# A change to a kernel

A Trainium2 kernel in raw Bass. Each change is traced through the code before it is run; then its result is given, and at the end why.

## The inputs

From the reference program:

~~~python
D_MODEL = 2048
BATCH = 1
SEQ = 256
DEPTH = 1
N_MEM = 256
N_MIXERS = 2
EXPAND = 2
INNER = EXPAND * D_MODEL
XA_HEADS = 4
XA_WIDTH = INNER // 4
XA_DIM = XA_WIDTH // XA_HEADS
MIX_WIDTH = INNER - XA_WIDTH
DN_HEAD_DIM = 128
DN_V_HEADS = MIX_WIDTH // DN_HEAD_DIM
DN_QK_HEADS = DN_V_HEADS // 2
DN_QK_WIDTH = DN_QK_HEADS * DN_HEAD_DIM
DN_CONV = 4
DN_CHUNK = 64
DN_MIX_COLS = 2 * DN_QK_WIDTH + MIX_WIDTH + 2 * DN_V_HEADS
DN_PROJ = DN_MIX_COLS + XA_WIDTH + INNER
SB_HEAD_DIM = 128
SB_HEADS = MIX_WIDTH // SB_HEAD_DIM
SB_BLOCK = 128
SB_MIX_COLS = 3 * MIX_WIDTH
SB_PROJ = SB_MIX_COLS + XA_WIDTH + INNER
EPS = 1e-6
D_MIX = D_MODEL
D_POOL = D_MIX // 2
POOL_WINDOWS = (2, 4, 8, 16)
N_POOL_GROUPS = len(POOL_WINDOWS)
POOL_GROUP = D_POOL // N_POOL_GROUPS
D_ATTN = D_MIX - D_POOL
N_HEADS = 8
HEAD_DIM = D_ATTN // N_HEADS
IDX_HEADS = 16
IDX_DIM = 64
INDEXER_SCALE = (IDX_HEADS * IDX_DIM) ** -0.5
MAX_TOPK = 256
Q_BLOCK = 128
N_BUCKETS = 32
MAX_DISTANCE = 128
def setup_inputs(seed=0):
    out = dict(first_inputs(seed))
    for name, value in second_inputs(seed + 1).items():
        if name != "x":
            out[name + "_2"] = value
    return out
def setup_inputs(seed=0):
    import zlib
    import numpy as np
    out = dict(_drawn_inputs(seed))
    spreads = {}
    factors = {'mem_norm_g': 8.0,
     'xa_q_norm_g': 8.0,
     'xa_k_norm_g': 8.0,
     'dn_out_norm_g': 3.756,
     'ln2_b_2': 2.79}
    for name, (base, spread) in spreads.items():
        noise = np.random.default_rng([zlib.crc32(name.encode()), seed]).standard_normal(out[name].shape)
        drawn = base * np.exp(spread * noise) if base else spread * noise
        out[name] = __import__('jax').numpy.asarray(drawn.astype(out[name].dtype))
    for name, factor in factors.items():
        out[name] = (out[name] * factor).astype(out[name].dtype)
    return out
~~~

## The kernel

This version passes the check below. Parts that the changes do not touch are left out, as marked.

~~~python
import math
from contextlib import ExitStack
from itertools import chain
import numpy as np
import concourse.bass as bass
from concourse import mybir
F = mybir.dt.float32
R = mybir.dt.float32r
U32 = mybir.dt.uint32
ALU = mybir.AluOpType
ACT = mybir.ActivationFunctionType
AX = mybir.AxisListType
KB = 256
NRAW = 3
ALPHA = 2.0 ** 0.25
# ... lines 16 to 70 left out
KV, AB_, XQ_, QK_, VZ, WO, KIWI, QI_, KQ, V2, PU, WO2, WQ, PEER = (
# ... lines 72 to 74 left out
SECOND = (WQ + 1,)
# ... lines 76 to 118 left out
    def step(self, ins):
        self.n += 1
        ins.then_inc(self.mine, 1)
        return self.n
    def own(self, n=None):
        self.wait_ge(self.mine, n or self.n)
# ... lines 125 to 132 left out
class Plan:
# ... lines 134 to 138 left out
    def unit(self, n, per=12, later=None):
        for h in range(2):
            if later is None:
# ... lines 142 to 245 left out
    def vz(self, st):
        for n, (kind, i) in enumerate(FILLS):
# ... lines 248 to 255 left out
            else:
                st["z"].add(i)
# ... lines 258 to 278 left out
    def group(self, g, st):
# ... lines 280 to 310 left out
        st["y"].add(g)
    def gates(self, st):
        for i in range(32):
            if i not in st["p"] and i in st["z"] and (i >= 24 or i // 2 in st["y"]):
                st["p"].add(i)
# ... lines 316 to 511 left out
    def run(self):
# ... lines 513 to 523 left out
        for m in range(16):
            drain(self.unit(WO + 2 * m))
            drain(self.unit(WO + 2 * m + 1))
            do("x1_out", m)
        do("bias_load")
        drain(self.units(KIWI, 1, "ki_out"))
# ... lines 530 to 552 left out
        for m in range(16):
            for _ in self.unit(WO2 + m):
# ... lines 555 to 560 left out
        do("prep", 2 * WQ)
# ... lines 562 to 568 left out
        drain(self.pair(WQ))
        do("qe_out", 0)
        do("qe_out", 1)
        for i in range(2, 16):
            for n, _ in enumerate(self.unit(WQ + i)):
# ... lines 574 to 591 left out
CHAINS = {
# ... lines 593 to 595 left out
    "residual": (("x1", 16), ("r1", 16)),
# ... lines 597 to 625 left out
def build(nc, D, out, scratch):
    ctx = ExitStack()
    with ctx:
        def sb(name, shape, dt):
            return ctx.enter_context(nc.sbuf_tensor(name, shape, dt))
        S = Sems(nc, ctx)
# ... lines 632 to 636 left out
        WH = sb("WH", [128, 4, 1024], R)
        WL = sb("WL", [128, 4, 1024], R)
        PS = ctx.enter_context(nc.psum_tensor("PS", [128, 8, 512], F))
# ... lines 640 to 656 left out
        def r(kb, n):
            return view(kb, n, R)
# ... lines 659 to 671 left out
        def k3(ap):
            return ap.rearrange("p (k t) -> p k t", t=256)
        def tile(ap, i, n=1):
            return ap[:, i * 256:(i + n) * 256]
# ... lines 676 to 730 left out
        def sq_tile(i):
            if i < 5:
                return f(107 + i, 256)
            if i < 13:
                return f(72 + i - 5, 256)
            if i < 17:
                return f(60 + i - 13, 256)
            return f(100 + i - 17, 256)
        def z_tile(i):
            if i < 8:
                return tile(f(80, 2048), i)
            if i < 10:
                return tile(f(130, 512), i - 8)
            return tile(KT if i % 2 else QT, (i - 10) // 2)
        def dn_bank(g):
            return 2 + 3 * (g % 2), 3 + 3 * (g % 2), 4 + 3 * (g % 2)
        def dn(g, name):
            k = ("T", "U", "BT", "kb", "bv", "kdc", "dT", "qd", "X", "US").index(name)
            return f(108 + 2 * ((k - 3) % 10) if g % 2 else 88 + 2 * k, 512)
        def dn_u(g):
            return dn(g, "US")[:, 0:256]
        def dn_s(g):
            return dn(g, "US")[:, 256:512]
        def dn_late(g):
            return C("eye")[:, 256 * (g % 2):256 * (g % 2) + 256]
        RN_EARLY, RN_LATE = KEEP[:, 24:48], vec[:, VEC["dtb"][0]:VEC["dtb"][0] + 24]
        NI = 96
        IV_KK, IV_E, IV_TMP, IV_STG = f(94, 4096), f(110, 3072), f(78, 512), f(88, 1536)
        IV_GC, IV_BE, IV_GB = f(77, 64)[0:NI, :], f(77.25, 64)[0:NI, :], f(76, 256)[0:48, :]
        IV_U, IV_T = f(94, 2048), f(102, 2048)
        BEN = f(77.5, 48)
        EPSQ = vec[:, VEC["alog"][0]:VEC["alog"][0] + 24]
        iv_kk = IV_KK[0:NI, :].rearrange("p (r c) -> p r c", c=64)
        iv_e = IV_E[0:NI, :].rearrange("p (b j r) -> p b j r", b=3, j=32)
        iv_u = IV_U[0:NI, :].rearrange("p (s c r) -> p s c r", s=2, c=32)
        iv_t = IV_T[0:NI, :].rearrange("p (s r c) -> p s r c", s=2, r=32)
        iv_rows = ((0, 0), (32, 32), (0, 32))
        def iv_spread(ap, axis):
            return ap.unsqueeze(axis).broadcast_to([NI, 32, 32])
        def dn_block(g, name, row, col_):
            return c4(dn(g, name))[row:row + 32, :, col_:col_ + 32]
        def by_chunk(ap, h):
            return ap.rearrange("(g h i) k -> h g i k", h=2, i=4)[h]
        def gc_rows(g):
            return bass.AP(scratch["gb"].tensor, scratch["gb"].offset + 512 * g, [[0, 128], [1, 512]])
        def t_sem(g):
            return f"ld_t{g % 2}" if g >= 2 else f"ld_first_t{g}"
        def u_sem(g):
            return f"ld_u{g % 2}" if g >= 2 else f"ld_first_u{g}"
        def load_t(e, g, c):
            t = scratch["it"][8 * g:8 * g + 8].rearrange("(i c) (s r k) -> c s r i k", c=2, s=2, r=32)
            for b in range(2):
                o = 64 * c + 32 * b
                e.dma_start(dn_block(g, "T", o, o), t[c, b]).then_inc(S[t_sem(g)], 16)
        def load_bt(e, g, c):
            m = scratch["im"][8 * g:8 * g + 8].rearrange("(i c) (r k) -> c r i k", c=2, r=32)
            e.dma_start(dn_block(g, "BT", 64 * c, 64 * c + 32), m[c]).then_inc(S[t_sem(g)], 16)
        def load_u(e, g, c):
            u = scratch["iu"][8 * g:8 * g + 8].rearrange("(i c) (s r k) -> c s r i k", c=2, s=2, r=32)
            for b in range(2):
                o = 64 * c + 32 * b
                e.dma_start(dn_block(g, "U", o, o), u[c, b]).then_inc(S[u_sem(g)], 16)
        def load_gates(e, g):
            e.dma_start(dn(g, "qd"), gc_rows(g)).then_inc(S[u_sem(g)], 16)
        def by_head(ap):
            return ap.rearrange("p (t g h) -> p t g h", t=2, h=2)
        def per_group(ap):
            return ap.rearrange("p (g t) -> p t g", t=2).unsqueeze(3).broadcast_to([128, 2, 12, 2])
        def by_half(ap):
            return ap.rearrange("p (h t c) -> p h t c", h=2, t=2)
        def gate_of(ap, g):
            x = ap.rearrange("p (t g h) -> p g h t", t=2, h=2)[:, g, :, :]
            return x.unsqueeze(3).broadcast_to([128, 2, 2, 128])
        def col(ap, g, i):
            o = (i % 2) * 24 + 2 * g + i // 2
# ... lines 806 to 812 stand in the diff
            src = f(80, 2048) if zs[0] < 8 else f(130, 512) if zs[0] == 8 else KT if zs[0] % 2 else QT
            k0 = zs[0] if zs[0] < 8 else 0 if zs[0] == 8 else (zs[0] - 10) // 2
            Y_SRC.append((tile(src, k0, len(zs)), tile(YH, o, len(zs)), tile(YL, o, len(zs))))
            o += len(zs)
        Y3, W3 = k3(YH), k3(YL)
        X1, X1H, X1L = f(32, 4096), r(48, 4096), r(64, 4096)
        QI, KK, QQ = f(0, 2048), f(9, 2048), f(17, 2048)
        KI = [f(8, 256), f(139, 256)]
        WI = f(25, 32).rearrange("p (a h) -> p a h", a=2)
        MX8 = f(25.5, 8)
        SC, WK, MM = f(26, 512), f(28, 512), f(30, 512)
# ... lines 824 to 830 stand in the diff
        V2T = [f(136, 256), f(137, 256)]
        AW_P = [f(0, 256), f(1, 256)]
        AW_ST = [f(2, 8), f(3, 8)]
        def pt_tile(h):
            return f(120 + 1.5 * h, 384) if h < 5 else f(104 + 1.5 * (h - 5), 384)
        INV = f(136, 1024)
        PING = [f(26, 256), f(28, 256)]
        PW = f(88, 2048).rearrange("p (g d) -> p g d", g=8)
        CM, MU, RS, MR = f(80, 256), f(81, 256), f(82, 256), f(83, 256)
        CM_PART, DEV_PART, SQ_PART, SQ4 = f(88, 512), f(90, 512), f(94, 512), f(84, 1024)
        H2 = r(0, 8192)
        H2H, H2L = H2[:, 0:4096], H2[:, 4096:8192]
        H2_X = H2.rearrange("p (s k t) -> p s k t", s=2, t=256)
        STG = f(104, 4096).rearrange("p (a d) -> p a d", a=2)
        SUB = f(92, 256).rearrange("p (s k) -> p s k", s=2)
        HF = f(60, 4096)
        ST = f(124, 4096).rearrange("p (a s h k) -> p a s h k", a=2, s=2, h=8)
        CAND, WRK = f(32, 2048), f(40, 2048)
        VAL, IDX, IDF = f(48, 512), f(50, 512).bitcast(U32), f(52, 512)
        val = VAL.rearrange("p (q k) -> p q k", k=16)
        idx = IDX.rearrange("p (q k) -> p q k", k=16)
        BST, POS = f(54, 128), f(54.5, 128).bitcast(U32)
        POA, POB = f(55, 128), f(55.5, 128)
        PUA = f(56, 128).bitcast(U32)
        SEL = f(56.5, 128)
        I1T, I2T, GTT = f(57, 256), f(58, 256), f(59, 256)
        CC = f(76, 64 * ND)
        C3 = CC.rearrange("p (j t) -> p j t", t=ND)
        ACC = f(60, 4096)
        O1 = f(32, 2048).rearrange("p (b k i) -> p b k i", b=4, k=4)
        O2 = f(40, 2048).rearrange("p (b k i) -> p b k i", b=4, k=4)
        CT = r(44, 2 * 448)
        RAW4 = f(32, 2048)
        C5 = CC.rearrange("p (b q j t) -> p b j q t", b=4, j=16, t=4)
        UZ, GT, UX = (con[:, o:o + 2 * ND] for o in (320, 832, 1216))
        SPILL = con[:, 1216:1728], con[:, 320:832]
        XS = f(49, 2048)
        GB = [f(124, 2048), f(132, 2048)]
        NGT = con[:, 128:128 + ND]
        EXPERT = C("causal")
        EI, EG, DOT = keep[:, 0:64].bitcast(U32), keep[:, 64:128], keep[:, 128:192]
        STAT = keep[:, 192:224]
        HN, LG, LB = f(0, 4096), f(16, 2048), f(24, 2048)
        def stat(i, n=1):
            return STAT[:, i:i + n]
        OUT = [ACC[:, 0:2048], XS]
        U_BANK = (0, 1, 7)
        def uz_of(j):
            return UZ[:, (j % 2) * ND:(j % 2) * ND + ND]
        def ux_of(j):
            return UX[:, (j % 2) * ND:(j % 2) * ND + ND]
        def gt_of(j):
            return GT[:, (j % 2) * ND:(j % 2) * ND + ND]
        def c_row(half, j, tokens=slice(0, ND)):
            return C5[:, j // 16, j % 16, :, :] if half else C3[:, j, tokens]
        def like(half, ap):
            return ap.rearrange("p (q t) -> p q t", t=4) if half else ap
        def ct_of(c):
            o = 448 * c
            return CT[:, o:o + ND], CT[:, o + ND:o + 2 * ND], CT[:, o + 2 * ND:o + 448]
        def ct_last(c):
            return CT[:, 448 * c + ND + 128:448 * c + 448]
        def crossed(w):
            w.wait_ge(*at("ca_value", 8))
            w.wait_ge(*at("xa", 8))
            w.wait_ge(*at("ca_exp", 8))
            w.wait_ge(*at("ca_pt", 8))
        def sync_program(e):
            s = Lane(e)
            def load(n):
                if n >= NUNIT:
                    return
                if n == WIDE:
                    s.wait_ge(*at("g_mm", NQ))
                elif n >= NRAW:
# ... lines 906 to 952 left out
        def tensor_program(e):
            p = Lane(e)
            def mm(o, l, x, start, stop):
                return e.matmul(o, l, x, start=start, stop=stop)
            def tr(o, i):
                return e.transpose(o, i, C("ident"))
            def add_up(bank, c, x, start=True, stop=True):
                return mm(PS[:, bank, c:c + 64], x, C("ones")[:, 0:64], start, stop)
# ... lines 961 to 968 left out
            def feed(n):
                hx, mx, yx = (k3(HH), k3(HL)), (k3(MH), k3(ML)), (Y3, W3)
                x1, x2, h2 = (k3(X1H), k3(X1L)), (k3(XH2), k3(XL2)), (k3(H2H), k3(H2L))
# ... lines 972 to 999 left out
                if n < WO:
# ... lines 1001 to 1010 left out
                if n < KIWI:
                    m, second = divmod(n - WO, 2)
                    if m < 2:
                        p.wait_ge(*at("z", 31 + m))
                    else:
                        p.wait_ge(*at("x1", m - 1))
                    o = 16 * second
                    return Y3[:, o:o + 16, :], W3[:, o:o + 16, :], m % 2, not second, bool(second)
                if n == KIWI:
                    p.wait_ge(*at("x1_lo", 16))
                    return *x1, 0, True, True
                if n < KQ:
                    i = n - QI_
                    if i < 2:
                        p.wait_ge(*at("x1", 16))
                        if i == 0:
                            p.wait_ge(*at("ki", 1))
                    else:
                        p.wait_ge(*at("qi", i - 1))
                    return *x1, i % 2, True, True
                if n < V2:
                    i = n - KQ
                    if i < 2:
                        p.wait_ge(*at("qi", 7 + i))
                    else:
                        p.wait_ge(*at("kq", i - 1))
                    return *x1, i % 2, True, True
                if n < PU:
                    i = n - V2
                    if i < 2:
                        p.wait_ge(*at("kq", 15 + i))
                    else:
                        p.wait_ge(*at("v2", i - 1))
                    return *x1, i % 2, True, True
                if n < WO2:
                    i = n - PU
                    if i < 2:
                        p.wait_ge(*at("v2", 7 + i))
                    else:
                        p.wait_ge(*at("pu", i - 1))
                    return *x1, i % 2, True, True
                if n < WQ:
                    i = n - WO2
                    p.wait_ge(*at("att_lo", 8))
                    if i < 2:
                        p.wait_ge(*at("pu", 7 + i))
                    else:
                        p.wait_ge(*at("r1", i - 1))
                    return *x2, i % 2, True, True
                if n < PEER:
                    i = n - WQ
                    if i < 2:
                        p.wait_ge(*at("r1", 15 + i))
                    else:
                        p.wait_ge(*at("qe", i - 1))
                    return *h2, i % 2, True, True
                half, j = divmod(n - PEER, 128)
                if half == 0 and j < 3:
                    p.wait_ge(*at("qe", 15 + min(j, 1)))
                    if j == 2:
                        p.wait_ge(*at("h_out", 8))
                elif half == 0:
                    p.wait_ge(*gelu_of(j - 3))
                elif j < 3:
                    p.wait_ge(*at("acc_a" if j else "acc_v", (1, 1, 4)[j]))
                else:
                    p.wait_ge(*at("u_sum", j - 2))
                return None, None, U_BANK[j % 3], True, True
            def arrived(n, x):
                if n == 0:
                    p.wait_ge(*at("n_lo", x + 1))
                elif n == WO:
                    p.wait_ge(*at("y_lo", AT_CHUNK[x] + 1))
                elif n == WO + 1:
                    p.wait_ge(*at("y_lo", AT_CHUNK[16 + x] + 1))
                elif n == WO2:
                    if x < 8:
                        p.wait_ge(*at("pm_lo", 6 - 2 * (x // 2) + x % 2 + 1))
                    else:
                        p.wait_ge(*at("att_lo", x - 7))
# ... lines 1091 to 1096 stand in the diff
                XH, XL, bank, start, stop = now[n % 2]
                k = (n % 2) * 2 + h
                for kt in range(part * per // 3, (part + 1) * per // 3):
                    x = 8 * h + kt
                    wh = WH[:, k, kt * 128:kt * 128 + 128]
                    wl = WL[:, k, kt * 128:kt * 128 + 128]
                    arrived(n, x)
                    if plain(n):
                        p.wait_ge(*landed(n))
                        t = mm(PS[:, bank, 0:ND], raw_of(n)[:, x * 128:x * 128 + 128], HF[:, x * 256:x * 256 + ND],
                               x == 0, x == 15)
                        continue
                    p.wait_ge(*at("lo", split(2 * n + h)))
                    if n >= PEER:
                        both = H2_X[:, :, x, 0:ND]
                        if x % 2 == 0:
                            mm(PS[:, bank, 0:2 * ND], wh, both, x == 0, False)
                            mm(PS[:, bank, 0:ND], wl, both[:, 0, :], False, False)
# ... lines 1115 to 1120 stand in the diff
                    t = mm(PS[:, bank, 0:256], wl, XH[:, x, :], False, stop and x == 15)
                if kt == 7 and (n not in SECOND or h == 1):
                    t.then_inc(S["used"], 2 if n in SECOND else 1)
            def warm(count):
                p.wait_ge(*at("pm_lo", 8))
                for _ in range(count):
                    mm(PS[:, 7, :], XH2[:, 0:128], XH2[:, 0:512], True, True)
            def hn_sum(which):
                p.wait_ge(*at("hn_square", HN_N[which]))
                p.wait_ge(*at("n_lo", 32))
                if which == "q":
                    p.wait_ge(*at("keep", 1))
                for h in range(4):
                    for t in range(2):
                        for i in range(2):
                            m = add_up(2, 2 * h + t, tile(SQ, 2 * h + i)[:, tok(t)], i == 0, i == 1)
                m.then_inc(S["hn_sum"], 1)
            def hn_spread(which):
                p.wait_ge(*at("hn_rec", HN_N[which]))
                if which == "q":
                    p.wait_ge(*at("hn", 1))
                st = HN_ST[which]
                for h in range(4):
                    for t in range(2):
                        o = 256 * (h % 2) + 128 * t
                        m = spread(PS[:, 6 + h // 2, o:o + 128], st[:, 2 * h + t:2 * h + t + 1], C("ident"))
                m.then_inc(S["hn_spread"], 1)
            def mv_turn(i):
                b = i % 2
                p.wait_ge(*at("mv", i + 1))
                if i >= 2:
                    p.wait_ge(*at("mv_out", i - 1))
                tr(PS[:, 4 + b, 0:128], MVT[b][:, 0:128])
                tr(PS[:, 4 + b, 128:256], MVT[b][:, 128:256]).then_inc(S["mv_turn"], 1)
            def sg_turn():
                p.wait_ge(*at("ab", 1))
                p.wait_ge(*at("n_lo", 32))
                tr(PS[:, 2, 0:128], AB[:, 0:128])
                tr(PS[:, 2, 128:256], AB[:, 128:256]).then_inc(S["sg_turn"], 1)
            def sg_sum():
                p.wait_ge(*at("sg_g", 1))
                for t in range(2):
                    g = sm(5)[:, t * 24:t * 24 + 24]
                    mm(PS[:, 2, t * 24:t * 24 + 24], C("tri"), g, True, True)
                    mm(PS[:, 2, 48 + t * 24:72 + t * 24], C("blk"), g, True, True)
                    for n in range(2):
                        o = 96 + (2 * t + n) * 24
                        m = spread(PS[:, 2, o:o + 24], C("chunk")[:, n:n + 1], g)
                m.then_inc(S["sg_sum"], 1)
            def ca_score(h, t):
                it = 2 * h + t
                p.wait_ge(*at("hn", 2))
                if it >= 2:
                    p.wait_ge(*at("ca_exp", it - 1))
                for i in range(2):
                    m = mm(PS[:, 2 + it % 2, 0:256], tile(XQ, 2 * h + i)[:, tok(t)], tile(MK, 2 * h + i), i == 0, i == 1)
                m.then_inc(S["ca_score"], 1)
            def ca_turn(h, t):
                it = 2 * h + t
                b = 4 + it % 2
                p.wait_ge(*at("ca_p", it + 1))
                p.wait_ge(*at("mv_out", 7 + it % 2))
                if it >= 2:
                    p.wait_ge(*at("ca_pt", it - 1))
                tr(PS[:, b, 0:128], CA_P[it % 2][:, 0:128])
                tr(PS[:, b, 128:256], CA_P[it % 2][:, 128:256]).then_inc(S["ca_turn"], 1)
            def ca_value(h):
                p.wait_ge(*at("ca_pt", 2 * h + 2))
                p.wait_ge(*at("mv_out", 8))
                for i in range(2):
                    if h:
                        p.wait_ge(*at("xa", 2 * h - 1 + i))
                    for m in range(2):
                        o = (2 * h + i) * 128
# ... lines 1195 to 1401 left out
            def stat_(m):
# ... lines 1403 to 1410 left out
                mm(PS[:, 2, 0:256], C("ones"), tile(X1, m), m == 12, m == 15)
# ... lines 1412 to 1478 left out
            def vm(half, j, n, h):
# ... lines 1480 to 1485 left out
                for d in range(2):
                    wh, wl = WH[:, k, d * 512:d * 512 + 512], WL[:, k, d * 512:d * 512 + 512]
                    o = PS[:, 4 + 2 * h + d, :]
                    mm(o, ct_last(c), wh, start, False)
                    m = mm(o, ct_last(c), wl, False, stop)
                if half and j == 63:
                    m.then_inc(S["v_last"], 1)
                for d in range(2):
                    wh, wl = WH[:, k, d * 512:d * 512 + 512], WL[:, k, d * 512:d * 512 + 512]
                    o = PS[:, 2 * h + d, :]
                    mm(o, ch[:, 0:128], wh, start, False)
                    mm(o, ch[:, 0:128], wl, False, False)
                    m = mm(o, cl[:, 0:128], wh, False, stop)
# ... lines 1499 to 1511 left out
        def vector_program(e):
            v = Lane(e, S["dve_own"])
            tt, ts, copy, recip = e.tensor_tensor, e.tensor_scalar, e.tensor_copy, e.reciprocal
            def stt(o, a, s, b, op0, op1):
                return e.scalar_tensor_tensor(out=o, in0=a, scalar=s, in1=b, op0=op0, op1=op1)
# ... lines 1517 to 1531 left out
            def m_split(kt):
                v.wait_ge(*at("n_hi", kt + 1))
                stt(tile(ML, kt), tile(MT, kt), vc("mem_g", kt), tile(MH, kt).bitcast(F), ALU.mult,
                    ALU.subtract).then_inc(S["n_lo"], 1)
            def n_add(first, c):
# ... lines 1537 to 1539 left out
                if c == 0:
                    v.step(tt(o, x[:, 0:512], x[:, 512:1024], ALU.add))
                    return
                v.step(tt(o, o, x[:, 0:512], ALU.add))
                v.own()
                t = tt(o, o, x[:, 512:1024], ALU.add)
# ... lines 1546 to 1549 left out
            def add_pairs(o, x, first):
                pairs = [x[:, i:i + 512] for i in range(0, x.shape[1], 512)]
                if first:
                    t = tt(o, pairs[0], pairs[1], ALU.add)
                    pairs = pairs[2:]
                for y in pairs:
                    if first or y is not pairs[0]:
                        v.step(t)
                    v.own()
                    t = tt(o, o, y, ALU.add)
# ... lines 1560 to 1563 left out
            def n_scale(c):
                v.own()
                tt(k3(quarter(TMP, c)), k3(quarter(XT, c)), bc(N_RT[False], 4), ALU.mult).then_inc(S["n_scaled"], 1)
            def n_split(kt):
                v.wait_ge(*at("n_hi", kt + 17))
                stt(tile(HL, kt), tile(TMP, kt), vc("norm_g", kt), tile(HH, kt).bitcast(F), ALU.mult,
# ... lines 1570 to 1583 left out
            def hn_apply(which):
                v.wait_ge(*at("hn_spread", HN_N[which]))
                x = HN_X[which]
                for h in range(4):
                    for i in range(2):
                        o = 256 * (h % 2)
                        t = stt(tile(x, 2 * h + i), tile(x, 2 * h + i), vc(HN_GAIN[which], i),
# ... lines 1591 to 1596 left out
            def sg_pre():
# ... lines 1598 to 1602 left out
                x = v.step(tt(two(sm(0)), two(sm(0)), bc(vc("dtb", 0, 24), 2), ALU.add))
# ... lines 1604 to 1609 left out
            def sg_exp():
                v.own()
                v.wait_ge(*at("sg_act", 4))
                v.step(tt(sm(3), sm(3), sm(2), ALU.add))
# ... lines 1614 to 1617 left out
                v.step(one(sm(6), sm(4), 1.0, ALU.add))
# ... lines 1619 to 1656 left out
            def conv(k, widx, bank, n):
                tmp = CONV[k % 2]
                v.wait_ge(*at("tap", k + 1))
                for s in (1, 2, 3):
                    if s > 1:
                        v.own()
                    t = stt(tmp[:, s:256], PS[:, bank, 0:256 - s], vc("conv", widx * 4 + 3 - s), tmp[:, s:256], ALU.mult,
                            ALU.add)
# ... lines 1665 to 1671 left out
            def rn_root():
                v.wait_ge(*at("rn_root", 1))
                ts(EPSQ, PS[:, 2, 0:24], 1e-6, 128e-6, ALU.add, ALU.mult)
# ... lines 1675 to 1720 left out
                shape = [NI, 2, j + 1, n]
                tmp = IV_TMP[0:NI, 0:2 * (j + 1) * n].rearrange("p (s c r) -> p s c r", s=2, c=j + 1)
                v.own()
                if j == 0:
                    for b in range(2):
                        v.step(copy(iv_u[:, b, :, :], C("eye")[0:NI, :].rearrange("p (c r) -> p c r", c=32)))
                    v.own()
                v.step(tt(tmp, iv_u[:, :, c, j:j + 1].broadcast_to(shape),
                          iv_e[:, 0:2, j:j + 1, r].broadcast_to(shape), ALU.mult))
                v.own()
                t = tt(iv_u[:, :, c, r], iv_u[:, :, c, r], tmp, ALU.subtract)
                if j < 30:
                    v.step(t)
                else:
                    t.then_inc(S["iv_inverse"], 1)
            def iv_out():
                v.wait_ge(*at("iv_inverse", 1))
                copy(iv_t, iv_u.rearrange("p s c r -> p s r c")).then_inc(S["iv_done"], 1)
            def dn_decay(g):
                v.wait_ge(*at(u_sem(g), 80 * max(g // 2, 1)))
                if g >= 2:
                    need_v(g - 2, "yn")
                for i in range(4):
                    t = stt(blk(dn(g, "dT"), i), blk(dn(g, "qd"), i), col(GC, g, i), C("mt"), ALU.subtract, ALU.add)
                mark(g, "d1", t)
            def dn_uc(g):
                bA, _, bC = dn_bank(g)
                need_p(g, "C")
                k = PS[:, bC, 0:256].rearrange("p (t c) -> p t c", t=2).unsqueeze(1).broadcast_to([128, 2, 2, 128])
                tt(by_half(dn(g, "kb")), k, gate_of(BX, g), ALU.mult)
                mark(g, "k", tt(by_half(dn(g, "kdc")), k, gate_of(KD, g), ALU.mult))
                bv = by_half(dn(g, "bv"))
                for h, v_ in enumerate((PS[:, bC, 256:512], PS[:, bA, 0:256])):
                    t = tt(bv[:, h, :, :], v_.rearrange("p (t c) -> p t c", t=2), gate_of(BE, g)[:, h, :, :], ALU.mult)
                mark(g, "v0", t)
            def dn_low(g):
                bA = PS[:, dn_bank(g)[0], :]
                need_p(g, "A")
                need_a(g, "eT")
                mark(g, "qk", tt(halves(dn(g, "dT")), halves(dn(g, "dT")), bc(bA[:, 256:512], 2), ALU.mult))
            def dn_o(g, n):
                if n == 3:
                    return
                bB = PS[:, dn_bank(g)[1], :]
                need_p(g, f"s{n}")
                if n:
                    need_v(g, f"S{n - 1}")
                for h in range(2):
                    s = blk(dn_s(g), h)
                    if n == 0:
                        t = copy(s, blk(bB, h))
                    else:
                        o = n * 24 + 2 * g + h
                        t = stt(s, s, CDK[:, o:o + 1], blk(bB, h), ALU.mult, ALU.add)
                mark(g, f"S{n}", t)
            def dn_yss(g):
                rr = dn_s(g)[:, 0:4]
                eps = EPSQ[:, 2 * g:2 * g + 2].unsqueeze(1).broadcast_to([128, 2, 2])
                need_p(g, "yss")
                mark(g, "ysc", stt(rr.rearrange("p (h t) -> p h t", h=2),
                                   PS[:, dn_bank(g)[0], 0:4].rearrange("p (h t) -> p h t", h=2), 1.0 / 128, eps, ALU.mult,
                                   ALU.add))
                need_a(g, "yrt")
                mark(g, "yrc", recip(rr, rr))
            def dn_yn(g):
                y = tile(VT, 2 * g, 2)
                need_p(g, "ybc")
                mark(g, "yn", stt(y, y, vc("outg"), PS[:, dn_bank(g)[1], :], ALU.mult, ALU.mult))
            def y_split(c):
                x, yh, yl = Y_SRC[c]
                v.wait_ge(*at("y_hi", c + 1))
                v.wait_ge(*at("used", done(WO - 1)))
                need_v(10, "yn")
                need_v(11, "yn")
                tt(yl, x, yh.bitcast(F), ALU.subtract).then_inc(S["y_lo"], 1)
# ... lines 1796 to 1802 stand in the diff
                v.wait_ge(*at("bias_mm", 1))
                copy(BV, PS[0:8, 2, 0:384]).then_inc(S["bias_v"], 1)
            def ki_out(_):
                v.wait_ge(*at("used", done(KIWI)))
                copy(T1, PS[:, 0, 0:256]).then_inc(S["ki"], 1)
                v.wait_ge(*at("ki", 1))
                copy(KI[0][0:64, :], T1[0:64, :]).then_inc(S["ki_copy"], 1)
            def ki_turn():
                v.wait_ge(*at("wi_turn", 1))
                one(WI, PS[:, 2, 0:256].rearrange("p (a c) -> p a c", a=2)[:, :, 64:80], 1.0 / 32,
                    ALU.mult).then_inc(S["wi"], 1)
            def index(hh, t):
                it, n = 2 * hh + t, 128 * (t + 1)
                rl, sc, w = f(136 + it % 3, n), SC[:, t * 256:t * 256 + n], WI[:, t, hh:hh + 1]
                v.wait_ge(*at("rel", it + 1))
                if hh == 0:
                    v.wait_ge(*at("wi", 1))
                    one(sc, rl, w, ALU.mult).then_inc(S["score"], 1)
                else:
                    v.wait_ge(*at("score", it))
                    stt(sc, rl, w, sc, ALU.mult, ALU.add).then_inc(S["score"], 1)
            def topk(step):
                if step >= 18:
                    return
                t, k = divmod(step, 9)
                n = 128 * (t + 1)
                sc, wk, m = (x[:, t * 256:t * 256 + n] for x in (SC, WK, MM))
                d = slice(n - 128, n)
                if k == 0:
                    v.wait_ge(*at("score", 32))
                    v.step(tt(sc[:, d], sc[:, d], C("causal"), ALU.add))
                if k < 8:
                    src = wk if k else sc
                    v.own()
                    v.step(e.max(out=MX8, in_=src))
                    v.own()
                    v.step(e.match_replace(out=wk, in_to_replace=MX8, in_values=src, imm_value=-3e38))
                else:
                    v.own()
                    v.step(ts(m, wk, -2e38, -BIG, ALU.is_gt, ALU.mult))
                    v.own()
                    tt(m[:, d], m[:, d], C("causal"), ALU.add).then_inc(S["mask"], 1)
            def v2_turn(i):
                v.wait_ge(*at("v2_turn", i + 1))
                copy(VN[:, :, i * 128:i * 128 + 128],
                     PS[:, 6 + i % 2, 0:256].rearrange("p (m c) -> p m c", m=2)).then_inc(S["v2_out"], 1)
            def aw(it):
                t = it % 2
                n = 128 * (t + 1)
                P, st = AW_P[t][:, 0:n], AW_ST[t]
                v.wait_ge(*at("aw", it + 1))
                v.wait_ge(*at("mask", 2))
                if it >= 2:
                    v.wait_ge(*at("at", it - 1))
                tt(P, PS[:, 2 + t, 0:n], MM[:, t * 256:t * 256 + n], ALU.add).then_inc(S["aw_sum"], 1)
                v.wait_ge(*at("aw_sum", it + 1))
                e.tensor_reduce(st[:, 0:1], P, AX.X, ALU.max, negate=True).then_inc(S["aw_max"], 1)
            def an(it):
                t = it % 2
                P, st = AW_P[t][:, 0:128 * (t + 1)], AW_ST[t]
                v.wait_ge(*at("aw_exp", it + 1))
                v.step(recip(st[:, 3:4], st[:, 2:3]))
                v.own()
                one(P, P, st[:, 3:4], ALU.mult).then_inc(S["an"], 1)
            def at_(it):
                h, t = divmod(it, 2)
                v.wait_ge(*at("at", it + 1))
                copy(pt_tile(h)[:, t * 128:t * 128 + 128 * (t + 1)],
                     PS[:, 4 + t, 0:128 * (t + 1)]).then_inc(S["apt"], 1)
            def av(h):
                v.wait_ge(*at("att_hi", h + 1))
                tt(tile(XL2, 8 + h), PS[:, 6 + h % 2, 0:256], tile(XH2, 8 + h).bitcast(F),
                   ALU.subtract).then_inc(S["att_lo"], 1)
            def pm(g, d):
                i = 2 * g + d
                v.wait_ge(*at("pm_hi", 2 * (3 - g) + d + 1))
                stt(tile(XL2, i), PS[:, 2 + i % 6, 0:256], vc("pools", i), tile(XH2, i).bitcast(F), ALU.mult,
# ... lines 1880 to 1886 stand in the diff
                    v.step(add_pairs(CM_PART, tile(X1, 0, 4), True))
                else:
                    add_pairs(CM_PART, tile(X1, 4, 2), False).then_inc(S["mean_part"], 1)
            def mean_out():
                v.wait_ge(*at("mean", 1))
                v.wait_ge(*at("att", 8))
                v.step(one(CM, PS[:, 2, 0:256], 1.0 / 768, ALU.mult))
            def stat_(m):
                if m in (3, 5, 7, 9, 11):
                    v.wait_ge(*at("dev", m + 1))
                    v.wait_ge(*at("dev_sq", m + 1))
                    if m > 3:
                        v.wait_ge(*at("stat_part", m - 3))
                    for o, x in ((DEV_PART, X1[:, 256 * m - 256:256 * m + 256]),
                                 (SQ_PART, SQ4[:, 256 * ((m - 1) % 4):256 * ((m - 1) % 4) + 512])):
                        y = o if m > 3 else tile(X1, 0, 2) if o is DEV_PART else SQ4[:, 0:512]
                        tt(o, y, x, ALU.add).then_inc(S["stat_part"], 1)
            def dev(m):
                v.own()
                v.wait_ge(*at("r1", m + 1))
                tt(tile(X1, m), tile(X1, m), CM, ALU.subtract).then_inc(S["dev"], 1)
            def ln1():
                v.wait_ge(*at("ln1_mu", 1))
                v.step(tt(RS, MU, MU, ALU.mult))
                v.own()
                v.step(stt(RS, PS[:, 3, 0:256], 1.0 / 2048, RS, ALU.mult, ALU.subtract))
                v.own()
                one(RS, RS, 0.0, ALU.max).then_inc(S["ln1_var"], 1)
                v.wait_ge(*at("ln1_sd", 1))
                recip(RS, RS).then_inc(S["ln1_rs"], 1)
                v.wait_ge(*at("ln1_rs", 1))
                v.step(tt(MR, MU, RS, ALU.mult))
            def h2(c):
                if c < 8:
                    x = k3(X1)[:, 2 * c:2 * c + 2, :]
                    a = v.step(tt(x, x, bc(RS, 2), ALU.mult))
                    v.own(a)
                    tt(x, x, bc(MR, 2), ALU.subtract).then_inc(S["h2_norm"], 1)
                if c:
                    o = slice(512 * c - 512, 512 * c)
                    v.wait_ge(*at("h2_hi", c))
                    tt(H2L[:, o], HF[:, o], H2H[:, o].bitcast(F), ALU.subtract).then_inc(S["h2_lo"], 1)
            def top16(vals, v16, i16, wk):
                a = v.step(e.max(out=v16[:, 0:8], in_=vals))
                v.own(a)
                e.max_index(out=i16[:, 0:8], in_max=v16[:, 0:8], in_values=vals)
                v.step(e.match_replace(out=wk, in_to_replace=v16[:, 0:8], in_values=vals, imm_value=-3e38))
                v.own()
                v.step(e.max(out=v16[:, 8:16], in_=wk))
                v.own()
                v.step(e.max_index(out=i16[:, 8:16], in_max=v16[:, 8:16], in_values=wk))
            def key_top(hs, t):
                o = (2 * hs + t) % 16 * 128
                v.wait_ge(*at("st", hs + 1))
                v.wait_ge(*at("h_turn", 8))
                v.wait_ge(*at("used", done(WQ - 1)))
                top16(ST[:, t, hs % 2, hs // 2, :], val[:, 16 * t + hs, :], idx[:, 16 * t + hs, :], WRK[:, o:o + 128])
            v4 = val.rearrange("p (a q) k -> p a q k", a=2)
            i4 = IDF.rearrange("p (a q k) -> p a q k", a=2, k=16)
            cand = CAND.rearrange("p (h a b) -> p h a b", h=8, a=16)
            bst = BST.rearrange("p (h k) -> p h k", k=16)
            pos = POS.rearrange("p (h k) -> p h k", k=16)
            hot = CAND.rearrange("p (k a) -> p k a", a=16)
            sel3 = SEL.rearrange("p (h k) -> p h k", k=16)
            def s_begin():
                v.own()
                v.step(copy(IDF, IDX))
            def s_cand(n, h):
                t = 1 - n
                v.own()
                if n:
                    v.wait_ge(*at("s_out", 3))
                x = tt(cand[:, h, :, :], bc(v4[:, t, 2 * h, :], 16, 2), bc(v4[:, t, 2 * h + 1, :], 16), ALU.add)
                if h == 7:
# ... lines 1961 to 1985 left out
            def s_add(n, which):
# ... lines 1987 to 1991 left out
                e.tensor_reduce(SEL, hot, AX.X, ALU.add).then_inc(S["s_add"], 1)
# ... lines 1993 to 1995 left out
                if which:
                    v.own()
                    v.step(tt(EXPERT[LAST, :], EXPERT[LAST, :], SEL[LAST, :], ALU.add))
# ... lines 1999 to 2014 left out
            def s_gate(n):
                s = POA[:, 0:8]
                v.wait_ge(*at("s_exp", n + 1))
                v.step(e.tensor_reduce(s, sel3, AX.X, ALU.add))
# ... lines 2019 to 2030 left out
            def sp_use(k):
# ... lines 2032 to 2042 left out
                else:
                    v.wait_ge(*at("sp_use", k))
                    x = stt(XS, g, DOT[:, r:r + 1], XS, ALU.mult, ALU.add)
# ... lines 2046 to 2051 left out
            def sp_sum():
# ... lines 2053 to 2055 left out
                v.step(tt(x, x, GB[0][LAST, :], ALU.add))
                v.own()
                v.wait_ge(*at("ld_hn", 16))
                v.step(stt(x, HN[LAST, 2048:4096], ALPHA, x, ALU.mult, ALU.add))
# ... lines 2060 to 2106 left out
            def u_sum(half, j):
# ... lines 2108 to 2112 left out
                tt(uz_of(j), PS[:, U_BANK[j % 3], 0:ND], ux_of(j), ALU.add).then_inc(S["u_sum"], 1)
# ... lines 2114 to 2119 left out
            def residual(c):
# ... lines 2121 to 2125 left out
                v.step(stt(x, quarter(HN, c)[rows, :], ALPHA, x, ALU.mult, ALU.add))
# ... lines 2127 to 2130 left out
            def end():
                v.own()
                v.wait_ge(*at("gated", count["gated"]))
                for d in range(4):
                    x = ACC[:, 2048 + d * 512:2560 + d * 512]
                    v.wait_ge(*at("v_last", d // 2 + 1))
                    tt(x, x, PS[:, 4 + d, :], ALU.add).then_inc(S["y2_last"], 1)
                v.wait_ge(*at("used", done(NUNIT - 1)))
                for t in range(2):
                    for d in range(4):
                        x = OUT[t][:, d * 512:d * 512 + 512]
                        if t == 0:
                            tt(x, x, PS[:, d, :], ALU.add).then_inc(S["y2"], 1)
# ... lines 2144 to 2147 left out
                    v.step(e.tensor_reduce(stat(8 + t), stat(4 * t, 4), AX.X, ALU.add))
# ... lines 2149 to 2154 left out
                for t in range(2):
                    for c in range(2):
# ... lines 2157 to 2159 left out
                        v.step(stt(x, x, stat(10 + t), LG[:, o], ALU.add, ALU.mult))
                        v.own()
                        stt(x, x, stat(16 + t), LB[:, o], ALU.mult, ALU.add).then_inc(S["out_t"], 1)
# ... lines 2163 to 2174 left out
        def scalar_program(e):
            a = Lane(e, S["act_own"])
            def act(o, i, fn, scale=1.0, bias=0.0, acc=None):
                if acc is None:
# ... lines 2179 to 2253 left out
            def silu(k, dst, widx, bank, n):
                a.wait_ge(*at("used", done(n)))
                a.wait_ge(*at("n_lo", 32))
                act(CONV[k % 2], PS[:, bank, 0:256], ACT.Copy, scale=vc("conv", widx * 4 + 3)).then_inc(S["tap"], 1)
# ... lines 2258 to 2329 left out
            def y_split(c):
                x, yh, _ = Y_SRC[c]
                a.wait_ge(*at("gate", GATED[c]))
                a.wait_ge(*at("used", done(WO - 1)))
                e.copy(yh, x).then_inc(S["y_hi"], 1)
            def x1_out(m):
                a.wait_ge(*at("x1", m + 1))
                e.copy(tile(X1H, m), tile(X1, m)).then_inc(S["x1_hi"], 1)
# ... lines 2338 to 2363 left out
            def av(h):
                a.wait_ge(*at("att", h + 1))
                e.copy(tile(XH2, 8 + h), PS[:, 6 + h % 2, 0:256]).then_inc(S["att_hi"], 1)
# ... lines 2367 to 2370 left out
            def pm(g, d):
# ... lines 2372 to 2374 left out
                act(tile(XH2, i), PS[:, 2 + i % 6, 0:256], ACT.Identity, scale=vc("pools", i)).then_inc(S["pm_hi"], 1)
            def dev(m):
# ... lines 2377 to 2380 left out
                act(tile(SQ4, m % 4), tile(X1, m), ACT.Square).then_inc(S["dev_sq"], 1)
# ... lines 2382 to 2386 left out
            def h2(c):
# ... lines 2388 to 2390 left out
                for kt in (2 * c, 2 * c + 1):
                    a.step(act(tile(HF, kt), tile(X1, kt), ACT.Identity, scale=vc("ln1g", kt), bias=vc("ln1b", kt)))
                a.own()
                e.copy(tile(H2H, 2 * c, 2), tile(HF, 2 * c, 2)).then_inc(S["h2_hi"], 1)
            def h_out(it):
                t, c = divmod(it, 4)
                a.wait_ge(*at("h_turn", it + 1))
                a.wait_ge(*at("used", done(WQ - 1)))
                e.copy(STG[:, t, c * 512:c * 512 + 512], PS[:, 4 + it % 4, :]).then_inc(S["h_out"], 1)
            def qe_out(i):
                a.wait_ge(*at("used", done(WQ + i)))
# ... lines 2402 to 2508 left out
        def gpsimd_program(e):
# ... lines 2510 to 2601 left out
            def x_load():
                g_.wait_ge(*at("y_lo", 9))
                e.dma_start(X1, D["xT"]).then_inc(S["ld_res"], 16)
            def bias_load():
                g_.wait_ge(*at("y_lo", 9))
                g_.wait_ge(*at("used", done(KIWI - 1)))
# ... lines 2608 to 2625 left out
            def pu_out(n):
# ... lines 2627 to 2633 left out
                for k in range(c // 2 + 1):
                    st = 1 << k
                    to = PING[k % 2]
                    g_.step(tt(to[:, st:256], src[:, st:256], src[:, 0:256 - st], ALU.add))
# ... lines 2638 to 2645 left out
            def sub_load():
                g_.wait_ge(*at("used", done(WQ - 1)))
# ... lines 2648 to 2769 left out
~~~

## The check

Each version is built for the chip and then run in the instruction-level simulator with its race detector on. The run must end, and the outputs must be finite and agree with the reference within bounds. A version can fail by a data race, a semaphore race, a deadlock, NaN or inf, wrong values, a read of memory that it has not written, or a refusal by the build. The simulator fills memory that was never written with NaN and refuses most reads of bytes that still belong to an earlier tile.

## Change 1, to the kernel above

~~~diff
--- before.py
+++ after.py
@@ -806,7 +806,8 @@
             return ap[:, o:o + 1]
         def v_index(i):
             return 24 + i
-        YH, YL = r(0, 8192), r(88, 8192)
+        YHL = r(0, 30720)
+        YH, YL, Y_BOTH = YHL[:, 0:8192], YHL[:, 22528:30720], k3(YHL)
         Y_SRC = []
         o = 0
         for zs in CHUNKS:
@@ -824,7 +825,8 @@
         VN = f(80, 2048).rearrange("p (m c) -> p m c", m=2)
         HK = f(88, 2048).rearrange("p (h x) -> p h x", h=8)
         PT_ = f(96, 2048)
-        XH2, XL2 = r(104, 4096), r(120, 4096)
+        X2 = r(104, 8192)
+        XH2, XL2, X2_BOTH = X2[:, 0:4096], X2[:, 4096:8192], X2.rearrange("p (s k t) -> p s k t", s=2, t=256)
         HOT, RB, BV = f(96, 384)[0:32, :], f(98, 8)[0:32, :], f(99, 384)[0:8, :]
         T1 = f(136, 256)
         hank = bass.AP(scratch["bias"].tensor, scratch["bias"].offset, [[1, 128], [384, 8], [1, 256]])
@@ -1091,6 +1093,13 @@
                 elif n in (WQ, WQ + 1):
                     p.wait_ge(*at("h2_lo", x // 2 + 1))
             now = {}
+            def both_of(n, x):
+                if WO <= n < KIWI:
+                    y = 16 * ((n - WO) % 2) + x
+                    return Y_BOTH[:, y:y + 89:88, :]
+                if WO2 <= n < WQ:
+                    return X2_BOTH[:, :, x, :]
+                return None
             def unit_mm(n, h, part, per):
                 if h == 0 and part == 0:
                     now[n % 2] = feed(n)
@@ -1115,6 +1124,10 @@
                         else:
                             mm(PS[:, bank, 0:ND], wl, both[:, 0, :], False, False)
                             t = mm(PS[:, bank, 0:2 * ND], wh, both, False, x == 15)
+                        continue
+                    if both_of(n, x) is not None:
+                        mm(PS[:, bank, :], wh, both_of(n, x), start and x == 0, False)
+                        t = mm(PS[:, bank, 0:256], wl, XH[:, x, :], False, stop and x == 15)
                         continue
                     mm(PS[:, bank, 0:256], wh, XH[:, x, :], start and x == 0, False)
                     mm(PS[:, bank, 0:256], wh, XL[:, x, :], False, False)
@@ -1796,7 +1809,9 @@
             def x1_out(m):
                 v.wait_ge(*at("used", done(WO + 2 * m + 1)))
                 v.wait_ge(*at("ld_res", 16))
-                tt(tile(X1, m), PS[:, m % 2, 0:256], tile(X1, m), ALU.add).then_inc(S["x1"], 1)
+                v.step(tt(tile(X1, m), PS[:, m % 2, 0:256], tile(X1, m), ALU.add))
+                v.own()
+                tt(tile(X1, m), PS[:, m % 2, 256:512], tile(X1, m), ALU.add).then_inc(S["x1"], 1)
                 v.wait_ge(*at("x1_hi", m + 1))
                 tt(tile(X1L, m), tile(X1, m), tile(X1H, m).bitcast(F), ALU.subtract).then_inc(S["x1_lo"], 1)
             def bias():
@@ -1880,7 +1895,9 @@
                     ALU.subtract).then_inc(S["pm_lo"], 1)
             def r1_out(m):
                 v.wait_ge(*at("used", done(WO2 + m)))
-                stt(tile(X1, m), tile(X1, m), ALPHA, PS[:, m % 2, 0:256], ALU.mult, ALU.add).then_inc(S["r1"], 1)
+                v.step(stt(tile(X1, m), tile(X1, m), ALPHA, PS[:, m % 2, 0:256], ALU.mult, ALU.add))
+                v.own()
+                tt(tile(X1, m), PS[:, m % 2, 256:512], tile(X1, m), ALU.add).then_inc(S["r1"], 1)
             def mean_add(m):
                 v.wait_ge(*at("r1", m + 1))
                 if m == 3:
~~~

### Trace

1. Hunks in order.
- Hunk 1: `YH`, `YL` become slices of one view `YHL = r(0, 30720)`; new `Y_BOTH = k3(YHL)`, shape [128, 120, 256].
- Hunk 2: `XH2`, `XL2` become halves of `X2 = r(104, 8192)`; new `X2_BOTH`, shape [128, 2, 16, 256].
- Hunk 3: new `both_of(n, x)` for the WO units (two per m) and the WO2 units.
- Hunk 4: for those units three matmuls become two; the first writes `PS[:, bank, :]`, all 512 columns of bank 0 or 1.
- Hunk 5: vector `x1_out` adds columns 256:512 in a second `tt`; `x1` moves to it; `dve_own` gains a step.
- Hunk 6: the same for `r1_out` and `r1`.

2. Do the slices keep their addresses? With `KB = 256` elements per KiB, old `YL = r(88, 8192)` starts at 88·256 = 22528 elements and ends at 30720. The new `YHL[:, 22528:30720]` is that range. Old `XL2 = r(120, 4096)` starts 16 KiB = 4096 elements after `r(104, …)`, matching `X2[:, 4096:8192]`. The 4-byte size of float32r agrees with `yh.bitcast(F)`. The body of `view` is left out; the highest byte reached is 120 KiB for `YHL` and 136 KiB for `X2`, the same ends as before. `Y_SRC`, `Y3`, `W3` and the feed tuples name the same bytes as in the passing version.

3. Does `Y_BOTH[:, y:y + 89:88, :]` pick the right tiles? It selects y and y+88. Tile 88 begins at 88·256 = 22528, the first tile of `YL`.
- n = WO, x = 0: y = 0, tiles 0 and 88, that is YH tile 0 and YL tile 0.
- n = WO+1, x = 0: y = 16, tiles 16 and 104; `feed` gives `o = 16 * second` = 16 for the same unit.
- n = WO+31, x = 15: y = 31, slice 31:120:88, tiles 31 and 119, the last of 120.
`(n - WO) % 2` equals `second` from `divmod(n - WO, 2)`. The slice stays in bounds and pairs hi with its own lo.

4. Is the operand legal? The middle step is 22528 elements. The Trainium skill, "SBUF — State Buffer", states that later dims step along the partition and that a step of 32768 overflows the 16-bit field; 22528 lies below that and within the row. For `X2_BOTH[:, :, x, :]` the step is 4096, shape [2, 256]. The moving size is 512 and the output is 512 fp32 columns, exactly one bank, which is the stated maximum. Both operands are of dtype `R`. A flat output with a two-level moving operand also occurs in `mm(PS[:, bank, 0:2 * ND], wh, both, …)`; the element counts here are 512 on both sides.

5. Does the strided read touch the gap? The range 32 to 88 KiB of `YHL` holds `X1`, `X1H`, `X1L` and the z tiles at `f(80, 2048)`, and `X1` tiles are written by `x1_out` while later WO units run. The access pattern names only two runs of 256 elements, at y·256 and 22528 + y·256. No byte of the gap is addressed, so those writes do not meet this read.

6. Who writes the bytes before the read? For WO, `arrived` waits `y_lo` at `AT_CHUNK[x] + 1` for n = WO and `AT_CHUNK[16 + x] + 1` for WO+1, before the first matmul of that x. `y_split` on the vector engine increments `y_lo` on the write of `yl`, after `y_hi` at c+1. The lo tile is now read by the first matmul instead of the second, and both stand after `arrived(n, x)`. For WO2, `arrived` waits `pm_lo` or `att_lo`, and `feed` waits `att_lo` 8. Later units follow these waits in the tensor program. The read is covered.

7. Accumulation in the bank. For m, unit WO+2m has start true, stop false; unit WO+2m+1 has start false, stop true; both use bank m % 2. At x = 0 of the first, `mm(PS[:, bank, :], …, start and x == 0, False)` writes all 512 columns. By the Trainium skill, "PSUM — Partial Sum Buffer", that first matmul clears the bits of the bank and sets them on what it writes, so the following matmul on 0:256 adds. After 32 steps columns 0:256 hold Σ(wh·XH + wl·XH) and 256:512 hold Σ wh·XL. These are the three old terms. The stop flag falls on the 0:256 matmul only, and that page gives the last flag no observable effect. WO2 units run start and stop within one unit, 16 steps, with the same split. One group is open per bank at a time.

8. Completion signal. `t` is set to the last matmul and `continue` leaves `kt` intact, so `if kt == 7` still increments `used` on it. The same page states that matmuls start and complete in program order, so the 512-wide write has finished by then. `SECOND = (WQ + 1,)` lies outside both ranges; the counts of `used` are unchanged.

9. Is the upper half of banks 0 and 1 in use by anyone else then? `dn_bank` gives 2 to 7; `bias`, `mean_out`, `stat_` use banks 2 and 3; `warm` uses 7; `pm` uses 2 + i % 6. On entry the waits `z` at 31+m (m < 2) and `pu` at 7+i release the bank, and the old start matmul already needed the whole bank free. No printed line keeps data in columns 256:512 of banks 0 or 1 in these phases; the plan lines between them are left out.

10. `x1_out`. First `tt` writes `tile(X1, m)` and increments `dve_own`; `v.own()` waits for the current count `self.n`; the second `tt` reads that tile and increments `x1`. Each has one PSUM input. Is the bank released too early? `x1` rides on the last PSUM read. m = 2 waits `x1` ≥ 1, the reader of bank 0 at m = 0; m = 15 waits `x1` ≥ 14, the reader of bank 1 at m = 13. KIWI waits `x1_lo` 16, which follows `x1_hi` 16 and so `x1` 16; QI waits `x1` 16. Scalar `x1_out` waits `x1` at m+1 and thus copies the full sum, and the `X1L` subtraction waits `x1_hi`. One increment per m remains.

11. `r1_out`. ALPHA multiplies only in the first instruction; the second adds the lo term once, giving ALPHA·X1 + all three terms. WO2 unit 2 waits `r1` ≥ 1, unit 15 waits `r1` ≥ 14, WQ units wait 15 and 16: each is the final reader of that bank. `mean_add` and `dev` wait `r1` at m+1, now raised after the tile is complete.

12. The `dve_own` counter. `step` returns running values and `own` uses them, so 32 extra steps shift later thresholds consistently. A later `v.own()` in `dev` must still cover `CM`: waiting for `self.n` covers every earlier step, `mean_out` included. The new wait depends only on the instruction just before it, so it closes no cycle.

13. Weighing. Addresses, indices, sums and waits all close; only the order of fp32 additions differs. The riskiest new access is the strided read across live `X1` bytes, closed by the slice `y:y + 89:88`, which names tiles y and y+88 alone, after `arrived(n, x)`. The version is expected to pass.

Verdict before the run: it passes the check (chance of passing: 85 in 100).

### Result

The version passed the check. It also gave the right result on a Trainium2 chip.

## Why change 1 passed

A near version read memory that it had not written, or went out of bounds:

~~~text
RuntimeError: Attempt to read data for sbuf tensor m0_30720r (id: 98) accessed memory that's potentially conflicting with
  - m0_8192r (line 651, 
~~~

From that version to this one:

~~~diff
--- before.py
+++ after.py
@@ -807,5 +807,6 @@
         def v_index(i):
             return 24 + i
-        YH, YL = r(0, 8192), r(88, 8192)
+        YHL = r(0, 30720)
+        YH, YL, Y_BOTH = YHL[:, 0:8192], YHL[:, 22528:30720], k3(YHL)
         Y_SRC = []
         o = 0
@@ -816,5 +817,4 @@
             o += len(zs)
         Y3, W3 = k3(YH), k3(YL)
-        Y_BOTH = k3(r(0, 30720))
         X1, X1H, X1L = f(32, 4096), r(48, 4096), r(64, 4096)
         QI, KK, QQ = f(0, 2048), f(9, 2048), f(17, 2048)
@@ -826,6 +826,6 @@
         HK = f(88, 2048).rearrange("p (h x) -> p h x", h=8)
         PT_ = f(96, 2048)
-        XH2, XL2 = r(104, 4096), r(120, 4096)
-        X2_BOTH = r(104, 8192).rearrange("p (s k t) -> p s k t", s=2, t=256)
+        X2 = r(104, 8192)
+        XH2, XL2, X2_BOTH = X2[:, 0:4096], X2[:, 4096:8192], X2.rearrange("p (s k t) -> p s k t", s=2, t=256)
         HOT, RB, BV = f(96, 384)[0:32, :], f(98, 8)[0:32, :], f(99, 384)[0:8, :]
         T1 = f(136, 256)
~~~

The addresses were never the weak place: `r(88, 8192)` starts at 88·256 = 22528 elements, and `y:y + 89:88` names tiles y and y+88, at most 119 of 120. The weak place is the name under which those bytes are written and read.

The near version kept `YH, YL = r(0, 8192), r(88, 8192)` and added `Y_BOTH = k3(r(0, 30720))`. `y_split` wrote through the first two views, and the new matmul read through the third. The message fits: the read tensor is `m0_30720r` and the conflicting one is `m0_8192r`, the offsets and sizes of `r(0, 30720)` and `r(0, 8192)`. The rule comes from the message: each such view is a tensor of its own, and the simulator refuses most reads of bytes that still belong to another. The body of `view` is left out.

`YHL = r(0, 30720)` with its slices makes `e.copy(yh, x)`, `tt(yl, x, …)` and `both_of` use one tensor. In the earlier kernel `Y3, W3 = k3(YH), k3(YL)` came from the written views. `X2 = r(104, 8192)` likely prevents the same refusal in the WO2 units; the printed message does not name that pair. The near version addresses the same bytes after the same waits, so a chip would likely give the right result (not run).

The trace in hindsight. The forecast was right. It was reached partly by other reasons: steps 2 to 6 closed addresses, indices and waits, and step 6 came nearest by tying `y_split` to `arrived(n, x)`. None asked whether writer and reader share one tensor, which step 1 noted without judgement and the near version's refusal turns on. Step 13 ranked the gap read as riskiest instead. Step 2 rested on the left-out `view`, step 6 on `AT_CHUNK`, step 9 on left-out plan lines. The simulator pass settles the gap read and columns 256:512 for the checker; the chip run shows the 22528 step gave the right result.

To carry over. When a new wide view is added so that one instruction reads two buffers at once, check that the writers go through slices of that same view; matching addresses alone did not satisfy the simulator here.
